# A change to a kernel

A Trainium2 kernel in Tile. Each change is traced through the code before it is run; then its result is given, and at the end why.

## The inputs

From the reference program:

~~~python
D_MODEL = 1024
BATCH = 1
SEQ = 256
DEPTH = 2
GRID_W = 64
CTX_LEN = 256
BRANCH_W = 256
HEAD_DIM = 64
N_BRANCHES = 4
N_MOD = 6
RWKV_HEADS = BRANCH_W // HEAD_DIM
RWKV_DECAY_LORA = 64
RWKV_A_LORA = 64
RWKV_G_LORA = 128
RWKV_COLS = 3 * BRANCH_W + RWKV_DECAY_LORA + RWKV_A_LORA + RWKV_G_LORA
RWKV_SPLITS = (BRANCH_W, 2 * BRANCH_W, 3 * BRANCH_W,
               3 * BRANCH_W + RWKV_DECAY_LORA, 3 * BRANCH_W + RWKV_DECAY_LORA + RWKV_A_LORA)
RWKV_GN_EPS = 64e-5
HYENA_COLS = 3 * BRANCH_W
HYENA_EMB = 33
HYENA_FILTER_HIDDEN = 64
HYENA_FAST_DECAY = 0.3
HYENA_SLOW_DECAY = 1.5
HYENA_TARGET = 1e-2
SCONV_COLS = 3 * BRANCH_W
ATTN_Q_HEADS = BRANCH_W // HEAD_DIM
ATTN_KV_HEADS = 2
Q_W = ATTN_Q_HEADS * HEAD_DIM
KV_W = ATTN_KV_HEADS * HEAD_DIM
ATTN_COLS = Q_W + 2 * KV_W
Q_BLOCK = 128
ROPE_THETA = 10000.0
RMS_EPS = 1e-6
GATE_COLS = N_BRANCHES * D_MODEL
OFF_HYENA = RWKV_COLS
OFF_SCONV = OFF_HYENA + HYENA_COLS
OFF_ATTN = OFF_SCONV + SCONV_COLS
TOP_K = 2
~~~

The reference program's inputs, by name, type and shape:

~~~text
x: float32 [1, 256, 1024]
c: float32 [1, 1024]
ctx: float32 [1, 256, 1024]
c_ctx: float32 [1024]
ada_w: float32 [2, 1024, 6144]
ada_b: float32 [2, 6144]
w_in: float32 [2, 1024, 7168]
rwkv_mu: float32 [2, 1024]
rwkv_w0: float32 [2, 2, 256]
rwkv_w_up: float32 [2, 2, 64, 256]
rwkv_a0: float32 [2, 2, 256]
rwkv_a_up: float32 [2, 2, 64, 256]
rwkv_g_up: float32 [2, 128, 256]
rwkv_k_k: float32 [2, 256]
rwkv_k_a: float32 [2, 256]
rwkv_r_k: float32 [2, 256]
rwkv_lnx_g: float32 [2, 256]
rwkv_lnx_b: float32 [2, 256]
hyena_conv: float32 [2, 3, 768]
hyena_w1: float32 [2, 33, 64]
hyena_b1: float32 [2, 64]
hyena_freq1: float32 [2, 64]
hyena_w2: float32 [2, 64, 64]
hyena_b2: float32 [2, 64]
hyena_freq2: float32 [2, 64]
hyena_w3: float32 [2, 64, 512]
hyena_skip: float32 [2, 256]
sconv_w: float32 [2, 3, 256]
attn_q_norm: float32 [2, 64]
attn_k_norm: float32 [2, 64]
w_branch: float32 [2, 4, 256, 1024]
w_out: float32 [2, 1024, 1024]
ln1_g: float32 [2, 1024]
ln1_b: float32 [2, 1024]
ln2_g: float32 [2, 1024]
ln2_b: float32 [2, 1024]
router_w: float32 [1024, 16]
router_bias: float32 [16]
exp_w1: float32 [2, 16, 1024, 512]
exp_w3: float32 [2, 16, 1024, 512]
exp_w2: float32 [2, 16, 512, 1024]
~~~

## The kernel

This version passes the check below. Parts that the changes do not touch are left out, as marked.

~~~python
import math
from contextlib import ExitStack
import numpy as np
import concourse.bass as bass
import concourse.tile as tile
from concourse import mybir
from concourse.bass import ds
from concourse._compat import with_exitstack
F32 = mybir.dt.float32
F32R = mybir.dt.float32r
I32 = mybir.dt.int32
U8 = mybir.dt.uint8
AF = mybir.ActivationFunctionType
OP = mybir.AluOpType
AX = mybir.AxisListType
D = 1024
# ... lines 17 to 20 left out
DE = 512
IN_COLS = 7168
ALPHA = (2 * DEPTH) ** 0.25
LN_EPS = 1e-6
GN_EPS = 64e-5
RMS_EPS = 1e-6
# ... lines 27 to 38 stand in the diff
        sizes = {0} | {q + 128 * k + 1 for q in set(room[p:]) for k in range(most // 128) if q + 128 * k < most}
        new = {}
        for (top, left), n in best.items():
            for v in sizes:
                if v <= min(top, left):
                    key = (most if p < 2 else v, left - v)
                    new[key] = max(new.get(key, 0), n + max(0, -(-(v - r) // 128)))
        best = new
    return max(best.values())
for _l in range(DEPTH):
    assert most_left(ROOM[_l], (4 - 2 * _l) * T, (2 - _l) * T) <= NOV[_l]
_CO = {}
def host_constants():
    f = np.float32
    cols = {}
    ident = np.eye(128, dtype=f)
    cols["ident"] = ident
# ... lines 56 to 61 left out
    cols["hones"] = hones
    i = np.arange(128)
    cols["tri"] = (i[:, None] < i[None, :]).astype(f)
    cols["ones"] = np.ones((128, 128), f)
# ... lines 66 to 69 left out
    cols["swap"] = sw
    half = 32
    inv = 10000.0 ** (-np.arange(0, half, 2, dtype=np.float64) / half)
    tt = np.arange(T)
    rows, colz = tt // 64, tt % 64
    ang = np.concatenate([rows[:, None] * inv, colz[:, None] * inv], -1)
    angc = np.repeat(ang, 2, axis=1).T
    angc = np.concatenate([angc, angc], 0)
    cols["cos"] = np.cos(angc).astype(f)
    cols["sin"] = np.sin(angc).astype(f)
# ... lines 80 to 82 left out
    cols["cT"] = cm.T.reshape(2, 128, 256).transpose(1, 0, 2).reshape(128, 512).astype(f)
    cols["sT"] = (-sm).T.reshape(2, 128, 256).transpose(1, 0, 2).reshape(128, 512).astype(f)
    cols["ci"] = (cm / 256).reshape(2, 128, 256).transpose(1, 0, 2).reshape(128, 512).astype(f)
    cols["si"] = (-sm / 256).reshape(2, 128, 256).transpose(1, 0, 2).reshape(128, 512).astype(f)
    t01 = np.linspace(0.0, 1.0, T, dtype=f)
    deltas = np.abs(np.linspace(math.log(1e-2) / 1.5, math.log(1e-2) / 0.3, C, dtype=f))
    win = np.exp(-t01[:, None].astype(np.float64) * deltas[None, :].astype(np.float64))
    cols["win"] = win.reshape(2, 128, 256).transpose(1, 0, 2).reshape(128, 512).astype(f)
    wpos = 2.0 * math.pi * np.arange(T, dtype=f)[:, None] / T
    fb = np.linspace(1e-4, 15, 16, dtype=f)[None, :]
    arg = (fb * wpos).astype(f).astype(np.float64)
# ... lines 94 to 96 left out
    cols["zT"] = zt
    cols["pr4"] = np.broadcast_to((4 - np.arange(4)).astype(f), (128, 4))
    cols["pr16"] = np.broadcast_to((16 - np.arange(16)).astype(f), (128, 16))
    cols["iota16"] = np.broadcast_to(np.arange(16).astype(f), (128, 16))
    e = np.zeros((128, 8, 32), f)
    for p in range(128):
        for c in range(8):
            e[p, c, p % 32 // 8 * 8 + c] = 1
    cols["iota"] = np.broadcast_to(np.arange(1, 129).astype(f), (128, 128))
    cols["lead"] = np.broadcast_to((np.array([2e5, 1e5] + [0] * 14) + 15 - np.arange(16)).astype(f), (128, 16))
# ... lines 107 to 113 stand in the diff
        off, parts = 0, []
        for k, v in cols.items():
            if pick(k):
                _CO[k] = (off, v.shape[1])
                off += v.shape[1]
                parts.append(np.asarray(v, f))
        blocks.append(np.ascontiguousarray(np.concatenate(parts, 1)))
# ... lines 121 to 128 left out
    return blocks[0], blocks[1], np.ascontiguousarray(np.concatenate(parts, 1).astype(f))
# ... lines 130 to 133 left out
def backbone(ctx: ExitStack, tc: tile.TileContext, a: dict, out: bass.AP, dbg=None):
    nc = tc.nc
    PE, ACT, DVE, POOL, SP = nc.tensor, nc.scalar, nc.vector, nc.gpsimd, nc.sync
# ... lines 137 to 139 left out
    dr = ctx.enter_context(tc.tile_pool(name="dr", bufs=1, space=bass.MemoryType.DRAM))
    ps = ctx.enter_context(tc.tile_pool(name="ps", bufs=1, space=PSUM))
    cnt = [0]
    def nm(s):
        cnt[0] += 1
        return f"{s}_{cnt[0]}"
    def wt(tag, shape, dt=F32, bufs=1):
        return wk.tile(shape, dt, tag=tag, name=nm(tag), bufs=bufs)
# ... lines 148 to 151 left out
    class Cut:
        def __init__(self, t):
            self.t, self.o = t, 0
        def __call__(self, n, parts=128):
            o = self.o
            self.o += n
            assert self.o <= self.t.shape[1]
# ... lines 159 to 169 left out
    def dump(name, ap):
        if dbg is not None and name in dbg:
# ... lines 172 to 187 left out
    PR = {}
# ... lines 189 to 192 left out
    def params():
# ... lines 194 to 197 left out
        for name, per in (("rwkv_mu", 8), ("rwkv_w0", 4), ("rwkv_a0", 4), ("rwkv_k_k", 2), ("rwkv_k_a", 2),
                          ("rwkv_r_k", 2), ("hyena_conv", 18), ("sconv_w", 6)):
            n = 2 * per
            SP.dma_start(prow[r0:r0 + n, :], rows_ap(a[name], 0, [[128, n], [1, 128]]))
            PR[name] = (r0, per)
            r0 += n
        for name in ("attn_q_norm", "attn_k_norm"):
            for hh in range(2):
                POOL.dma_start(prow[r0:r0 + 2, hh * 64:hh * 64 + 64], rows_ap(a[name], 0, [[64, 2], [1, 64]]))
# ... lines 207 to 212 left out
        assert r0 <= 128
        return prow
    def params_end(prow):
# ... lines 216 to 218 left out
        DVE.tensor_scalar(pd, pc, 0.5, None, op0=OP.mult)
        assert PR["rwkv_mu"] == (0, 8)
# ... lines 221 to 223 left out
    def col(name, l, j, t=pc):
        r, per = PR[name]
        i = r + l * per + j
# ... lines 227 to 238 left out
    def rsqrt(dst, x, n, add, tag="ln", scale=1.0):
        v = wt(f"rsq_v_{tag}", [128, 24 if tag == "at" else 4], bufs=1 if tag == "at" else 2)[:, :n]
# ... lines 241 to 244 left out
        if n <= 4:
            return POOL.tensor_tensor(dst, v, mhalf[:, :n], op=OP.pow).ins
        h = wt(f"rsq_h_{tag}", [128, 24 if tag == "at" else 4], I32, bufs=1 if tag == "at" else 2)[:, :n]
        DVE.tensor_scalar(h, v.bitcast(I32), 1, None, op0=OP.logical_shift_right)
        y = wt(f"rsq_y_{tag}", [128, 24 if tag == "at" else 4], I32, bufs=1 if tag == "at" else 2)[:, :n]
        DVE.tensor_scalar(y, h, -1.0, float(0x5F3759DF), op0=OP.mult, op1=OP.add)
        yf = y.bitcast(F32)
        t = wt(f"rsq_t_{tag}", [128, 24 if tag == "at" else 4], bufs=1 if tag == "at" else 2)[:, :n]
# ... lines 253 to 257 left out
    def split(src, hi, lo):
        first = ACT.activation(hi, src, AF.Copy)
        DVE.tensor_tensor(lo, src, hi.bitcast(F32), op=OP.subtract)
        return first.ins
# ... lines 262 to 283 left out
        PE.matmul(o, lh, rh, start=start, stop=False)
        PE.matmul(o, ll, rh, start=False, stop=False)
        PE.matmul(o, lh, rl, start=False, stop=stop)
# ... lines 287 to 290 left out
        return unit(tag, bufs=2 if tag == "ring" else 1)
# ... lines 292 to 298 left out
    def ada_steps(l, g):
        st = {}
        def fetch(k):
            st[k] = load(a["ada_w"], l * D * 6144 + k * 6144 + 2048 * g, [[8 * 6144, 128], [1, 2048]])
        def step(k):
            if k not in st:
                fetch(k)
# ... lines 306 to 309 left out
            for q in range(4):
                PE.matmul(po[32 * q:32 * q + 32, :], csf[:, 2 * k:2 * k + 32], t[:, 512 * q:512 * q + 512],
                          start=(k == 0), stop=(k == 7), skip_group_check=True)
# ... lines 313 to 329 left out
        if l == 0 and g == 0:
            for k in range(8):
                fetch(k)
        return [lambda k=k: step(k) for k in range(8)]
    pend = []
    def pump(n):
        for _ in range(min(n, len(pend))):
# ... lines 337 to 358 left out
    after = [None]
    def bn_part(st, x, h):
        DVE.bn_stats(st[:, h, :], x[:, 512 * h:512 * h + 512])
    def moments(dst, x, st=None, total=None):
        ag = wt("ln_ag", [128, 3], bufs=4)
        rs = wt("ln_rs", [128, 1], bufs=4)
        if total is None:
            if st is None:
# ... lines 367 to 373 left out
        ACT.activation(dst, x, AF.Square, bias=ag[:, 0:1], accum_out=ag[:, 1:2])
        after[0] = rsqrt(rs, ag[:, 1:2], 1, LN_EPS, scale=1.0 / D)
# ... lines 376 to 379 left out
        ACT.activation(dst, x, AF.Identity, scale=rs, bias=ag[:, 2:3])
    last = {}
    def go(eng, f, behind=None):
        with ExitStack() as st:
            if behind is not None:
                st.enter_context(tc.issue_after(behind))
            r = f()
        last[eng] = r.ins
        return r
    def spread(room, x, total, between):
# ... lines 390 to 392 left out
        go(ACT, lambda: ACT.activation(room, x, AF.Square, bias=ag[:, 0:1], accum_out=ag[:, 1:2]))
        if between is not None:
# ... lines 395 to 398 left out
    def ln_plain(dst, x, on_act, total=None):
# ... lines 400 to 404 left out
    def norm(dst, x, g, b, quick, mo, total=None):
# ... lines 406 to 415 left out
    def load_x(l, tiles):
        us = {}
        for i in tiles:
# ... lines 419 to 423 left out
    def sin_of(dst, x, k):
# ... lines 425 to 427 left out
        c2 = float((np.array([2 * math.pi - c1], np.float32).view(np.uint32) & np.uint32(0xFFFFF000)).view(np.float32)[0])
# ... lines 429 to 433 left out
    def hyena_filter(l):
        A, B = Cut(unit("R7")), Cut(unit("R8"))
# ... lines 436 to 438 left out
        w3, w1, w2, sk, kx = A(512, 64), A(64, 33), A(64, 64), A(256, 1), A(256, 64)
        q.dma_start(w1, a["hyena_w1"][l])
        q.dma_start(w2, a["hyena_w2"][l])
        q.dma_start(w3, a["hyena_w3"][l])
# ... lines 443 to 449 left out
        for j, (w, b, f) in enumerate(((w1, "hyena_b1", "hyena_freq1"), (w2, "hyena_b2", "hyena_freq2"))):
# ... lines 451 to 454 left out
        for tq in range(2):
            q = rps()
            PE.matmul(q, hd[:, tq * 128:tq * 128 + 128], w3, start=True, stop=True)
# ... lines 458 to 476 left out
    def build_hT(l, late=None):
        A = [unit("R9"), unit("TZ")]
        XT = [unit(t).rearrange("p (k c) -> p k c", c=512) for t in (("R0", "R1") if late else ("R4", "R8"))]
        hh, hl = [], []
        def parts():
            hh.extend(big("hA"))
            hl.extend(big("hB"))
        def modulate(k2, tp, src):
            ts_ = slice(tp * 256, tp * 256 + 256)
            m = MCOL[l]
            for j in range(2):
                k = 2 * k2 + j
                x, h, lo = XT[k // 4][:, k % 4, ts_], hh[k // 4][:, k % 4, ts_], hl[k // 4][:, k % 4, ts_]
                c1, c0 = m[:, tp, 1, k:k + 1], m[:, tp, 0, k:k + 1]
# ... lines 491 to 527 left out
    def build_hT1(arrive, second, third, ups):
        A = [unit("R9"), unit("TZ")]
        XT = [unit(t).rearrange("p (k c) -> p k c", c=512) for t in ("R4", "R8")]
        hh, hl = big("hA"), big("hB")
# ... lines 532 to 541 left out
        def modulate(tp, k2):
# ... lines 543 to 548 left out
            for j in range(2):
# ... lines 550 to 552 left out
                c1, c0 = m[:, tp, 1, k:k + 1], m[:, tp, 0, k:k + 1]
# ... lines 554 to 588 left out
        for c0, c1 in zip((n0,) + cuts, cuts + (512,)):
# ... lines 590 to 599 left out
        ACT.activation(dst, src, AF.Copy, scale=col("rwkv_mu", l, blk, pe))
# ... lines 601 to 616 left out
    def rwkv(l, hT, ctx_out):
# ... lines 618 to 675 left out
        def finish():
# ... lines 677 to 679 left out
            for g in range(t0 // 128, 4):
# ... lines 681 to 688 left out
                for h in range(4):
                    hs = slice(h * 64, h * 64 + 64)
# ... lines 691 to 693 left out
                for h in range(4):
                    hs = slice(h * 64, h * 64 + 64)
# ... lines 696 to 709 left out
    def rwkv_pair(l, s, b, emit, kTb, rTb, V, Y, wad, wa, bon, N8, TZ, FZ):
# ... lines 711 to 714 left out
        F = Cut(unit("R4"))
        kkr, kkd, at, lw = F(256), F(256), F(256), F(256)
# ... lines 717 to 723 left out
        hl = slice(2 * b, 2 * b + 2)
        ACT.activation(kkr, k_, AF.Copy, scale=col("rwkv_k_k", l, b))
        ACT.activation(at, k_, AF.Square, scale=col("rwkv_k_k", l, b))
# ... lines 727 to 784 left out
        qs = [rps(), rps()]
# ... lines 786 to 836 left out
        for lev in (levs if True else levs[1:]):
# ... lines 838 to 841 left out
            xs = wt("XS", [128, 8, 64])
            ACT.activation(xs.rearrange("p a b -> p (a b)"), q, AF.Copy)
            for u4 in range(2):
                q = rps()
                for j in range(4):
                    m = 4 * u4 + j
                    for hp in heads:
                        PE.matmul(q[hp, j * 128:j * 128 + 64], xs[hp, m, :], TZ[hp, m, 0, :], start=True, stop=True)
                    for hp in heads:
                        PE.matmul(q[hp, j * 128 + 64:j * 128 + 128], TZ[hp, m, 0, :], xs[hp, m, :],
# ... lines 852 to 859 left out
        xs = wt("XS", [128, 8, 64])
        ACT.activation(xs[lo_], q[lo_].rearrange("p (m t) -> p m t", m=8), AF.Copy)
# ... lines 862 to 865 left out
        for m in range(4):
            PE.matmul(q[lo_, m * 64:m * 64 + 64], TZ[lo_, m, 0, :], xs[lo_, m, :], start=True, stop=True)
        for m in range(4, 8):
            PE.matmul(q[hi_, m * 64 - 256:m * 64 - 192], xs[lo_, m, :], TZ[lo_, m, 0, :], start=True, stop=True)
        ACT.activation(FZ[lo_, 0:4, hi_], q[lo_, :256].rearrange("p (m t) -> p m t", m=4), AF.Copy)
        ACT.activation(FZ[hi_, 4:8, lo_], q[hi_, :256].rearrange("p (m t) -> p m t", m=4), AF.Copy)
        yield
        bs = slice(b * 128, b * 128 + 128)
        for step in range(2):
            for d in range(2):
# ... lines 876 to 879 left out
                gs = slice(g * 128, g * 128 + 128)
# ... lines 881 to 885 left out
                for q, hp in zip(qh, heads):
# ... lines 887 to 890 left out
                for q, hp in zip(qh, heads):
                    if emit:
                        PE.matmul(q[:, 256:384], be[hp, gs], ar[hp, g, 1, :], start=True, stop=True)
                for h, q in enumerate(qh):
# ... lines 895 to 907 left out
                for h in range(2):
                    PE.matmul(q[:, h * 64:h * 64 + 64], am[:, h, :128], Vg[:, h * 64:h * 64 + 64],
                              start=(first or h == 0), stop=first, skip_group_check=True)
                if not first:
                    PE.matmul(q[:, :128], ar[:, g, 0, :], S, start=False, stop=True, skip_group_check=True)
# ... lines 913 to 915 left out
                for h in range(2):
                    hv = slice(h * 64, h * 64 + 64)
                    PE.matmul(q[:, hv], FZ[:, 4 * d + 2 * g + h, :], R[:, hv], start=True, stop=True)
                W = wt("Wn", [128, 128], bufs=2)
                ACT.activation(W, q[:, :128], AF.Copy)
                if update:
# ... lines 922 to 927 left out
                    PE.matmul(q[:, :128], kb[:, 1, :], W, start=False, stop=True)
                if emit:
                    q2 = rps()
                    if not first:
                        PE.matmul(q2[:, :128], ar[:, g, 1, :], S, start=True, stop=False, skip_group_check=True)
                    for h in range(2):
                        hv = slice(h * 64, h * 64 + 64)
                        PE.matmul(q2[:, hv], am[:, h, 128:256], Vg[:, hv], start=first, stop=False,
                                  skip_group_check=True)
                        PE.matmul(q2[:, hv], am[:, h, 256:], W[:, hv], start=False, stop=True, skip_group_check=True)
# ... lines 938 to 949 left out
    def hyena(l, block, n0, kf):
        W_ = 512 - n0
        streams = range(W_ // 256)
        A = Cut(unit("R7"))
        yT = wt("y1", [128, 1024]).rearrange("p (b t) -> p b t", b=2)
        x0 = [A(W_) for _ in range(2)]
        uu = [A(512) for _ in range(2)]
# ... lines 957 to 982 left out
        for s in streams:
# ... lines 984 to 998 left out
            for b in range(2):
                for i, (m, mat, jb) in enumerate(((0, "ci", 0), (0, "ci", 1), (1, "si", 0), (1, "si", 1))):
# ... lines 1001 to 1008 left out
    def sconv(l, block, n0):
        W_ = 512 - n0
        A = Cut(unit("R5"))
        B = A if n0 else Cut(unit("R6"))
        bt = [A(W_) for _ in range(2)]
        ct = [A(W_) for _ in range(2)]
        cv = [B(W_) for _ in range(2)]
# ... lines 1016 to 1029 left out
    def attention(l, hT, ctx_out):
        n0 = 0 if ctx_out else 256
        A, B = Cut(unit("R5")), Cut(unit("R6"))
        kt, qs = A(512), [A(512), A(512)]
# ... lines 1034 to 1057 left out
        for qb in range(2):
            src = proj(w[:, :, qb], hT, n0)
            ACT.activation(tr[:, n0:], src, AF.Square)
            ACT.activation(qs[qb][:, n0:], src, AF.Copy, scale=col("attn_q_norm", l, 0))
# ... lines 1062 to 1068 left out
        rsqrt(rs, s0, 24, RMS_EPS, "at")
        for t in qs + [kt]:
# ... lines 1071 to 1081 left out
        DVE.tensor_tensor(kt, kt, q, op=OP.mult)
        rs8 = s0
        DVE.tensor_scalar(rs8, rs, 0.125, None, op0=OP.mult)
        yT = wt("y3", [128, 1024]).rearrange("p (b t) -> p b t", b=2)
        R = unit("R9")
        PTs = [R[:, :1024], R[:, 1024:], PT.rearrange("p j t -> p (j t)"), wt("y0", [128, 1024])]
        PTs = [t.rearrange("p (j t) -> p j t", j=4) for t in PTs]
        ap2 = [P_, tr]
        for s in ((0, 1) if ctx_out else (1,)):
            nk = 256 * (s + 1)
            for tt in range(2):
                g = 2 * s + tt
                gs = slice(g * 128, g * 128 + 128)
                for qb in range(2):
                    qq = [rps(), rps()]
                    for kv in range(2):
                        kp = slice(64 * kv, 64 * kv + 64)
                        PE.matmul(qq[kv][:, :nk], qs[qb][kp, gs], kt[kp, :nk], start=True, stop=True)
                    for kv, q in enumerate(qq):
# ... lines 1101 to 1113 left out
            for kv in range(2):
                q = ops()
                for j in range(nk // 128):
                    for qb in range(2):
                        PE.matmul(q[64 * qb:64 * qb + 64, :256], V[:, j, 64 * kv:64 * kv + 64], PTs[2 * kv + qb][:, j, :],
                                  start=(j == 0), stop=(j == nk // 128 - 1), skip_group_check=True)
# ... lines 1120 to 1123 left out
    def merge(l, hT, n0, ys, order, finish):
# ... lines 1125 to 1131 left out
        for oi, n in enumerate(order):
# ... lines 1133 to 1146 left out
            for db in range(8):
# ... lines 1148 to 1160 left out
                cs = slice((db % 2) * 128, (db % 2) * 128 + 128)
# ... lines 1162 to 1176 left out
    def out_proj(l, m, n0, tiles, consume):
        mh, ml = m
        for half in range(2):
            wsp = []
            for j in range(2):
                wv = load(a["w_out"], l * D * D + 4 * j * 128 * D + 512 * half, [[D, 128], [128 * D, 4], [1, 512]])
                for x in range(2):
                    u = unit((("R3", "R8", "hA0", "hB0"), ("R8", "R4", "cv0", "cv1"))[half][2 * j + x], F32R)
# ... lines 1185 to 1187 left out
                    wsp.append((hi, lo))
            for i in tiles:
                c0 = i * 128 - n0
                q = acc()
                for k in range(8):
                    hi, lo = wsp[k // 2]
                    mm3(q, (mh[k // 4][:, k % 4, c0:c0 + 128], ml[k // 4][:, k % 4, c0:c0 + 128]), (hi[:, k % 2, :], lo[:, k % 2, :]),
                        k == 0, k == 7)
                consume(i, half, q)
    def places(P, iota, q, nt, n, w):
        return DVE.tensor_tensor(P.rearrange("p i (x t) -> p i x t", x=n),
                                 iota[:, None, None, :w].to_broadcast([128, nt, n, w]),
                                 q[:, :, :, None].to_broadcast([128, nt, n, w]), op=OP.is_equal)
    def gather(P, hh, hl, dst):
        nt = len(hh)
        for k4 in range(2):
            q = ops()
            for j in range(4):
                ks = slice((4 * k4 + j) * 128, (4 * k4 + j) * 128 + 128)
                for i in range(nt):
                    for x, src in enumerate((hh[i], hl[i])):
                        PE.matmul(q[:, j * 128:j * 128 + 128], src[:, ks], P[:, i, :], start=(i == 0 and x == 0),
                                  stop=(i == nt - 1 and x == 1))
            ACT.activation(dst[:, 4 * k4:4 * k4 + 4, :].rearrange("p k t -> p (k t)"), q, AF.Copy)
        return dst
    banks = {"n": 0}
# ... lines 1214 to 1230 stand in the diff
            act = wt("XS", [128, 512])
            ACT.activation(act, p1, AF.Silu)
            if i % 2 == 0:
                aas["n"] += 1
                u = wt(("y2", "y3")[aas["n"] % 2], [128, 1024])
            t = u[:, i % 2 * 512:i % 2 * 512 + 512]
            DVE.tensor_tensor(t.rearrange("p (k c) -> p c k", k=4), act.rearrange("p (c k) -> p c k", k=4),
                              p3.rearrange("p (c k) -> p c k", k=4), op=OP.mult)
            q = ops()
            for jj in range(4):
                PE.transpose(q[:, jj * 128:jj * 128 + 128], t[:, jj * 128:jj * 128 + 128], ident)
            DVE.tensor_copy(t, q)
# ... lines 1243 to 1258 stand in the diff
            for h in range(2):
                ACT.activation(yo[:, h * 512:h * 512 + 512], p[h], AF.Copy)
            ACT.dma_start(d, yo)
    def moe(l, hh, hl, s, nt, crit, closing):
        M1, M2 = Cut(wt("gt", [128, 512], bufs=2)), Cut(wt("gt", [128, 512], bufs=2))
        N_ = nt * 16
        G = 4 * nt
        def te(M):
            return M(N_).rearrange("p (i e) -> p i e", e=16)
        TT = DVE.tensor_tensor
        sel, sm, o1, o2, tmp, oh = [te(M1) for _ in range(6)]
# ... lines 1270 to 1277 stand in the diff
        token = fixed[:, 16:20]
        fixed = [fixed[:, c:c + 16] for c in (0, 20, 36, 52, 68)]
        TT(sel, s, rbias[:, None, :].to_broadcast([128, nt, 16]), op=OP.add)
        v = sel.rearrange("p i (g x y) -> p (i g) x y", g=4, x=2)
        c2 = kk.rearrange("p i (y z) -> p (i y) z", z=2)[:, :2 * G].rearrange("p (x g) z -> p x g z", x=2)
# ... lines 1283 to 1302 left out
        DVE.tensor_reduce(mx, gs, axis=AX.X, op=OP.max)
# ... lines 1304 to 1310 left out
        before = ex
# ... lines 1312 to 1316 left out
        PE.matmul(q[:, :N_], cc("tri"), oh.rearrange("p i e -> p (i e)"), start=True, stop=False, skip_group_check=True)
        PE.matmul(q[:, 16:32], cc("ones"), oh[:, 0], start=False, stop=nt == 2, skip_group_check=True)
        if nt == 4:
            PE.matmul(q[:, 32:64], cc("ones"), before[:, 2:4].rearrange("p i e -> p (i e)"), start=False, stop=True,
                      skip_group_check=True)
# ... lines 1322 to 1328 stand in the diff
            for j in range(tiles):
                if j % 2 == 0:
                    u = unit(("R4", "R8")[xu[0] % 2])
                    xu[0] += 1
                out.append(u[:, j % 2 * D:j % 2 * D + D].rearrange("p (k t) -> p k t", k=8))
            return out
        def rows_of(P):
            q = ops()
            for i in range(nt):
                PE.matmul(q[:, 0:1], P[:, i, :], token[:, i:i + 1], start=(i == 0), stop=(i == nt - 1))
            ix = wt("m_ix", [128, 1], I32, bufs=4)
            DVE.tensor_copy(ix, q[:, 0:1])
            if xu[2] % 2 == 0:
                xu[1] = unit(("hA0", "hA1", "hB0")[xu[2] // 2 % 3])
            t = xu[1][:, xu[2] % 2 * D:xu[2] % 2 * D + D]
            xu[2] += 1
            POOL.indirect_dma_start(out=t, out_offset=None, in_=hrow,
                                    in_offset=bass.IndirectOffsetOnAxis(ap=ix[:, 0:1], axis=0))
            return t
        def turned(t, dst):
            for k4 in range(2):
                q = ops()
                for j in range(4):
                    ks = slice((4 * k4 + j) * 128, (4 * k4 + j) * 128 + 128)
# ... lines 1353 to 1392 stand in the diff
        DVE.tensor_copy(pos, qv)
        DVE.tensor_copy(ct, q[:, 64:80])
        U = wt("y1", [128, 1024]).rearrange("p (x a b) -> p x a b", x=4, b=16)
        key, rank, base, room = ov[:, 0], ov[:, 1:2], ov[:, 2:3], ov[:, 3:4]
        DVE.scalar_tensor_tensor(key, ct, 16.0, fixed[0], op0=OP.mult, op1=OP.add)
# ... lines 1398 to 1408 left out
        qs = wt("Ss", [128, 128], bufs=2)[:, :nt * 16].rearrange("p (i e o) -> p i e o", i=nt, o=1)
        TT(prod, qp[:, :, None, :].to_broadcast([128, nt, 16, 16]), by_place[:, None].to_broadcast([128, nt, 16, 16]),
           op=OP.mult)
        DVE.tensor_reduce(qs, prod, axis=AX.X, op=OP.add)
        qs = qs[:, :, :, 0]
# ... lines 1414 to 1416 left out
        for j, o in enumerate((o1, o2)):
# ... lines 1418 to 1423 left out
        for o, c in ((room, 1), (base, 2)):
# ... lines 1425 to 1429 left out
        TT(over, ct, room[:, 0], op=OP.subtract)
        DVE.tensor_scalar(left, over, 0.5, None, op0=OP.is_gt)
        for k in range(1, (nt * 128 - min(ROOM[l]) + 127) // 128):
# ... lines 1433 to 1437 left out
        TT(ex[:, :NOV[l]], upto[:, None, :].to_broadcast([128, NOV[l], 16]),
           i16[:, :NOV[l], None].to_broadcast([128, NOV[l], 16]), op=OP.is_le)
        DVE.tensor_reduce(exr[:, 16:16 + NOV[l]], ex[:, :NOV[l]], axis=AX.X, op=OP.add)
        DVE.tensor_scalar(exi[:, 16:16 + NOV[l]], exr[:, 16:16 + NOV[l]].rearrange("p a b -> p (a b)"), 15.0, None, op0=OP.min)
        TT(over, upto, left, op=OP.subtract)
        DVE.tensor_scalar(over, over, 128.0, float(XB), op0=OP.mult, op1=OP.add)
        TT(over, over, room[:, 0], op=OP.subtract)
        TT(over, over, base[:, 0], op=OP.subtract)
        TT(kk, pos, room.to_broadcast([128, nt, 16]), op=OP.is_ge)
        TT(kk, kk, over[:, None, :].to_broadcast([128, nt, 16]), op=OP.mult)
        TT(pos, pos, kk, op=OP.add)
        TT(pos, pos, base.to_broadcast([128, nt, 16]), op=OP.add)
        rf = wt("m_rf", [128, nt, 2, 1])
        for j, o in enumerate((o1, o2)):
# ... lines 1452 to 1456 left out
        DVE.tensor_scalar(ro, rf.rearrange("p i j o -> p i (j o)"), 1.0 - XB, None, op0=OP.add)
# ... lines 1458 to 1462 left out
        def half(w, e, x):
            n = a[w].shape[3]
            per = 2048 // n
            if isinstance(e, int):
                t = load(a[w], (l * NE + e) * D * DE + x * 2048, [[4096, 128], [1, 2048]])
            else:
                t = ring()
                SP.dma_start(t.rearrange("p (k c) -> p k c", k=per), a[w][l][ds(e, 1)]
# ... lines 1471 to 1504 stand in the diff
            DVE.tensor_scalar(ro, ro, -128.0, None, op0=OP.add)
            places(P, iota, q2[:, 0], nt, 1, 128)
# ... lines 1507 to 1514 stand in the diff
    hrow = dr.tile([512, D], F32, tag="hrow", name="hrow")
    yd = dr.tile([XB + 128 * max(NOV), D], F32, tag="yd", name="yd")
    load_x(0, (0, 1, 2, 3))
    for l in range(DEPTH):
        ctx_out = l < DEPTH - 1
        n0 = 0 if ctx_out else 256
        tiles = [0, 1, 2, 3] if ctx_out else [2, 3]
        streams = (0, 1) if ctx_out else (1,)
        if l == 0:
# ... lines 1524 to 1526 left out
            ahead.append(win(0, 11))
# ... lines 1528 to 1535 left out
            with tc.issue_after(MCOL["last"].ins):
# ... lines 1537 to 1540 left out
        else:
            order = ExitStack()
            for ins in (last[POOL], gated[0]):
                order.enter_context(tc.issue_after(ins))
# ... lines 1545 to 1552 left out
        if l == 0:
            z = wt("XS", [128, 4, 128]).rearrange("p a b -> p (a b)")
            POOL.memset(z, 0.0)
            for j in range(max(NOV)):
                for h in range(2):
                    POOL.dma_start(yd[XB + j * 128:XB + j * 128 + 128, h * 512:h * 512 + 512], z)
# ... lines 1559 to 1569 left out
        load_x(l, tiles)
        for i in tiles:
# ... lines 1572 to 1575 left out
        sts = {i: wt("ln_st1", [128, 2, 6], bufs=4) for i in tiles}
        def consume(i, half, q):
            hs = slice(512 * half, 512 * half + 512)
            t = TM[:, (nn[0] % 4) * 512:(nn[0] % 4) * 512 + 512]
            nn[0] += 1
            DVE.tensor_tensor(t, q, ga[i // 2][:, hs], op=OP.mult)
            eng = DVE if half == 1 and i == tiles[-1] else POOL
            eng.tensor_tensor(X[i][:, hs], X[i][:, hs], t, op=OP.add)
            bn_part(sts[i], X[i], half)
        out_proj(l, mpair, n0, tiles, consume)
# ... lines 1586 to 1591 left out
        sc_ = wt("m_s", [128, 4, 16])[:, :len(tiles), :]
# ... lines 1593 to 1595 left out
        room = [slots[j] for j in ((1, 1, 3, 0) if ctx_out else (1, 2))]
        hh, hl = [], []
        def parts(ii):
# ... lines 1599 to 1602 left out
            hh.append(h)
            hl.append(lo)
            return POOL.tensor_tensor(lo, slots[ii], h.bitcast(F32), op=OP.subtract)
        q = ops()
        for ii, i in enumerate(tiles):
# ... lines 1608 to 1618 left out
            m_, rs = spread(room[ii], x, total, scaled if room[ii] is not t else None)
            if room[ii] is t:
# ... lines 1621 to 1635 left out
        la = ACT.activation(sc_.rearrange("p i e -> p (i e)"), q[:, :16 * len(tiles)], AF.Tanh, scale=0.5)
        lp = la
        for ii in range(len(hh), len(tiles)):
            lp = parts(ii) or lp
        DVE.tensor_scalar(sc_, sc_, 0.5, 0.5, op0=OP.mult, op1=OP.add)
        rows = {}
        def closing(l=l, streams=streams, rows=rows):
            GF, G2 = unit("ring", bufs=2), unit("ring", bufs=2)
            rows["g"], rows["b"] = bc_row(G2[:, :D], a["ln2_g"], l * D), bc_row(G2[:, D:], a["ln2_b"], l * D)
            for s in streams:
                rows[s] = mod_row(GF[:, s * D:s * D + D], l, s, 5)
            if l == 0:
                rg["tags"], rg["n"] = ("R3",), 0
                ahead.append(win(1, 11))
        ri, gw = moe(l, hh, hl, sc_, len(tiles), (la.ins,) if ctx_out else (la.ins, lp.ins), closing)
        u0, u1 = unit("R0"), unit("R1")
        ups = [(u0[:, :D], u0[:, D:]), (u1[:, :D], u1[:, D:])]
        if ctx_out:
            ups = [(wt("y0", [128, D]), wt("y1", [128, D])), (wt("y2", [128, D]), wt("y3", [128, D]))] + ups
        for ii, i in enumerate(tiles):
            ya, yb = ups[ii]
            for j, t in ((0, ya), (1, yb)):
                POOL.indirect_dma_start(out=t, out_offset=None, in_=yd,
                                        in_offset=bass.IndirectOffsetOnAxis(ap=ri[:, ii, j:j + 1], axis=0))
        def arrive(ii):
            ya, yb = ups[ii]
            before = residual.get(ii - 2)
            gated[:] = [go(ACT, lambda: ACT.activation(ya, ya, AF.Copy, scale=gw[:, 0, ii])).ins]
            go(DVE, lambda: DVE.scalar_tensor_tensor(ya, yb, gw[:, 1, ii], ya, op0=OP.mult, op1=OP.add), before)
            go(DVE, lambda: DVE.tensor_tensor(ya, ya, rows[tiles[ii] // 2], op=OP.mult))
        mos, residual = {}, {}
        gated = []
        def second(ii):
            i, u = tiles[ii], ups[ii][0]
            total = wt("ln_sm", [128, 1], bufs=4)
            residual[ii] = go(DVE, lambda: DVE.scalar_tensor_tensor(X[i], X[i], ALPHA, u, op0=OP.mult, op1=OP.add,
                                                                    accum_out=total)).ins
            ag, rs = mos[ii] = spread(u, X[i], total,
                                      lambda m: DVE.scalar_tensor_tensor(ups[ii][1], X[i], m, rows["g"], op0=OP.add, op1=OP.mult))
        def third(ii):
            i = tiles[ii]
            total = wt("ln_sx", [128, 1], bufs=4)
            go(DVE, lambda: DVE.scalar_tensor_tensor(X[i], ups[ii][1], mos[ii][1], rows["b"], op0=OP.mult, op1=OP.add,
# ... lines 1679 to 1683 left out
        else:
# ... lines 1685 to 1687 left out
            for ii, i in enumerate(tiles):
                third(ii)
                ACT.dma_start(rows_ap(out, (i - 2) * 128 * D, [[D, 128], [1, D]]), X[i])
_INS = ['x', 'c', 'ctx', 'c_ctx', 'ada_w', 'ada_b', 'w_in', 'rwkv_mu', 'rwkv_w0', 'rwkv_w_up', 'rwkv_a0', 'rwkv_a_up',
# ... lines 1692 to 1694 left out
        'router_bias', 'exp_w1', 'exp_w3', 'exp_w2']
# ... lines 1696 to 1711 left out
~~~

## The check

Each version is built for the chip and then run in the instruction-level simulator with its race detector on. The run must end, and the outputs must be finite and agree with the reference within bounds. A version can fail by a data race, a semaphore race, a deadlock, NaN or inf, wrong values, a read of memory that it has not written, or a refusal by the build. The simulator fills memory that was never written with NaN and refuses most reads of bytes that still belong to an earlier tile. Tile gives a tile its slot at its first write; tiles of one tag take their slots in the order in which the code first writes them, while other ready work may be reordered; a deadlock over slots is found when the kernel is built. The race detector takes semaphore waits and drains, with what follows from them, as order. Queue order serves between TensorE's matmuls and transposes, except in the row-tile case below; on another engine it does not order a compute instruction's write after an earlier compute instruction's read, whatever the distance. It also counts as data races, when nothing orders them, two engines on one PSUM bank and 32-partition quadrant, reads included; two matmuls from different row tiles of one tiling mode into one bank and quadrant; and two Pool instructions in which different Q7 cores both read or both write the same 16 partitions, the cores being counted from each operand's start partition. A wait on an engine's compute instruction covers its earlier compute instructions. Most reads of SBUF or PSUM bytes last written under another tensor's name are refused, padding included.

## Change 1, to the kernel above

~~~diff
--- before.py
+++ after.py
@@ -27,12 +27,36 @@
 KAPPA = math.exp(-0.5)
 CUT = 0
 FIN = (1, 1)
-ROOM = ([128, 128, 384, 256, 128, 128] + [64] * 10, [64, 64, 128, 128] + [64] * 12)
-WORK = ([(0, 1, 1), (1, 1, 1), (14, 2, 1), (2, 1, 3), (12, 2, 1), (3, 1, 2), (10, 2, 1), (4, 1, 1), (5, 1, 1),
-         (8, 2, 1), (6, 2, 1)],
-        [(0, 2, 1), (2, 1, 1), (3, 1, 1)] + [(p, 2, 1) for p in range(4, 16, 2)])
-XB = max(sum(r) for r in ROOM)
-NOV = (10, 5)
+PLAN = ([[[(0, 128)]],
+         [[(1, 64), (7, 64)]],
+         [[(2, 128)], [(2, 128)], [(2, 32), (5, 96)]],
+         [[(8, 64), (9, 32), (10, 32)]],
+         [[(3, 128)], [(3, 64), (6, 64)]],
+         [[(4, 96), (14, 32)]],
+         [[(11, 32), (12, 32), (13, 32), (15, 32)]]],
+        [[[(0, 64), (1, 64)]],
+         [[(2, 96), (15, 32)]],
+         [[(3, 64), (4, 64)]],
+         [[(5, 64), (6, 32), (7, 32)]],
+         [[(8, 32), (9, 32), (10, 32), (11, 32)]],
+         [[(12, 32), (13, 32), (14, 64)]]])
+def places_of(plan):
+    room, base, rows, at = [0] * 16, [None] * 16, [], 0
+    for group in plan:
+        rows.append(at)
+        for t in group:
+            c = 0
+            for p, w in t:
+                if base[p] is None:
+                    base[p] = at + c
+                assert base[p] + room[p] == at + c and (w == 128 or c % 32 == w % 32 == 0) and c + w <= 128
+                room[p] += w
+                c += w
+            at += 128
+    return room, base, rows, at
+ROOM, BASE, FIRST, ROWS = zip(*(places_of(p) for p in PLAN))
+XB = max(ROWS)
+NOV = (14, 10)
 def most_left(room, total, most):
     best = {(most, total): 0}
     for p, r in enumerate(room):
@@ -107,7 +131,7 @@
     cols["token"] = (np.arange(4)[None, :] * 128 + np.arange(128)[:, None]).astype(f)
     for l in range(DEPTH):
         cols[f"room{l}"] = np.broadcast_to(np.array(ROOM[l], f), (128, 16))
-        cols[f"base{l}"] = np.broadcast_to((np.cumsum(ROOM[l]) - ROOM[l]).astype(f), (128, 16))
+        cols[f"base{l}"] = np.broadcast_to(np.array(BASE[l], f), (128, 16))
     early = ("win", "zT", "iota", "lead", "token", "room0", "base0", "room1", "base1")
     blocks = []
     for pick in (lambda k: k not in early, lambda k: k in early):
@@ -1214,17 +1238,24 @@
     def xbank():
         banks["n"] += 1
         return (acc, rps, rps, acc, rps, lambda: bank("ada", 1))[banks["n"] % 6]()
-    def expert_in(xs, w1, w3, n):
-        W = 128 // n
+    def strips(t):
+        out, c = [], 0
+        for p, w in t:
+            while w:
+                n = 128 if w == 128 else 64 if w >= 64 and c % 64 == 0 else 32
+                out.append((p, c, n))
+                c, w = c + n, w - n
+        return out
+    def expert_in(xs, w1, w3, group):
         pp = []
         for w in (w1, w3):
             qs = [xbank() for _ in xs]
             for k in range(8):
-                for x in range(n):
-                    c = slice(W * x, W * x + W)
-                    for q, t in zip(qs, xs):
-                        PE.matmul(q[c, :], t[:, k, c], w[x](k), start=(k == 0), stop=(k == 7),
-                                  skip_group_check=n > 1)
+                for q, t, g in zip(qs, xs, group):
+                    for p, c0, n in strips(g):
+                        c = slice(c0, c0 + n)
+                        PE.matmul(q[c, :], t[:, k, c], w[p](k), start=(k == 0), stop=(k == 7),
+                                  skip_group_check=n < 128)
             pp.append(qs)
         aa = []
         for i, (p1, p3) in enumerate(zip(*pp)):
@@ -1243,16 +1274,15 @@
             aa.append(t.rearrange("p (k t) -> p k t", k=4))
         return aa
     aas = {"n": 0}
-    def expert_out(aa, w2, n, ydst):
-        W = 128 // n
+    def expert_out(aa, w2, group, ydst):
         py = [[xbank(), xbank()] for _ in aa]
         for k in range(4):
             for h in range(2):
-                for x in range(n):
-                    c = slice(W * x, W * x + W)
-                    for p, t in zip(py, aa):
-                        PE.matmul(p[h][c, :], t[:, k, c], w2[x](k)[:, h * 512:h * 512 + 512], start=(k == 0),
-                                  stop=(k == 3), skip_group_check=n > 1)
+                for o, t, g in zip(py, aa, group):
+                    for p, c0, n in strips(g):
+                        c = slice(c0, c0 + n)
+                        PE.matmul(o[h][c, :], t[:, k, c], w2[p](k)[:, h * 512:h * 512 + 512], start=(k == 0),
+                                  stop=(k == 3), skip_group_check=n < 128)
         for p, d in zip(py, ydst):
             aas["y"] = aas.get("y", 0) + 1
             yo = wt("y1", [128, 1024]) if aas["y"] % 2 else unit("R7")[:, :1024]
@@ -1270,8 +1300,8 @@
         gs, go = [M1(4 * nt).rearrange("p (i g) -> p i g", g=4) for _ in range(2)]
         qp, pos, kk = te(M2), te(M2), te(M2)
         ct, ov = M1(16), M1(64).rearrange("p (x e) -> p x e", e=16)
-        iota = M2(128)
-        ex = M2(160).rearrange("p (n e) -> p n e", e=16)
+        iota = wt("Wn", [128, 128], bufs=2)
+        ex = M2(240).rearrange("p (n e) -> p n e", e=16)
         POOL.dma_start(iota, a["cse"][:, _CO["iota"][0]:_CO["iota"][0] + 128])
         fixed = wt("Wn", [128, 128], bufs=2)[:, :84]
         POOL.dma_start(fixed, a["cse"][:, _CO["lead"][0]:_CO["lead"][0] + 84])
@@ -1322,7 +1352,7 @@
         PE.matmul(q[:, 64:80], cc("ones"), before[:, nt, :], start=True, stop=True, skip_group_check=True)
         qv = q[:, :N_].rearrange("p (i e) -> p i e", e=16)
         DVE.scalar_tensor_tensor(qp, qv, 1.0, oh, op0=OP.add, op1=OP.mult)
-        work = WORK[l]
+        work = PLAN[l]
         xu = [0, None, 0]
         def room_for(tiles):
             out = []
@@ -1353,40 +1383,40 @@
                     PE.transpose(q[:, j * 128:j * 128 + 128], t[:, ks], ident)
                 ACT.activation(dst[:, 4 * k4:4 * k4 + 4, :].rearrange("p k t -> p (k t)"), q, AF.Copy)
             return dst
+        def choices(g, queue, dt):
+            seen = {}
+            for j, t in enumerate(work[g]):
+                P = wt("y0", [128, 1024], dt)[:, j % 2 * 512:j % 2 * 512 + nt * 128]
+                P = P.rearrange("p (i t) -> p i t", i=nt)
+                c, x = 0, 0
+                while x < len(t):
+                    p, w = t[x]
+                    n = 1
+                    if not seen.get(p):
+                        while x + n < len(t) and t[x + n] == (p + n, w) and not seen.get(p + n):
+                            n += 1
+                    qj = queue[:, :, p:p + n]
+                    if seen.get(p):
+                        qj = wt("m_rq", [128, 2, 4, 2], bufs=1)[:, 0, :nt, :1]
+                        DVE.tensor_scalar(qj, queue[:, :, p:p + 1], float(-seen[p]), None, op0=OP.add)
+                    marks.append(places(P[:, :, c:c + n * w], iota, qj, nt, n, w).ins)
+                    for y in range(n):
+                        seen[p + y] = seen.get(p + y, 0) + w
+                    c, x = c + n * w, x + n
+                assert c == 128
+                yield P
         def chosen_rows(g, queue):
-            p0, n, tiles = work[g]
-            out = []
             if xu[2] % 2:
                 xu[2] += 1
-            for j in range(tiles):
-                P = wt("y0", [128, 1024])[:, j % 2 * 512:j % 2 * 512 + nt * 128]
-                P = P.rearrange("p (i t) -> p i t", i=nt)
-                qj = queue[:, :, p0:p0 + n]
-                if j:
-                    qj = wt("m_rq", [128, 2, 4, 2], bufs=1)[:, 0, :nt, :1]
-                    DVE.tensor_scalar(qj, queue[:, :, p0:p0 + 1], -128.0 * j, None, op0=OP.add)
-                marks.append(places(P, iota, qj, nt, n, 128 // n).ins)
-                out.append(rows_of(P))
-            return out
+            return [rows_of(P) for P in choices(g, queue, F32)]
         def inputs(g, queue):
-            p0, n, tiles = work[g]
-            out = []
-            for j, dst in enumerate(room_for(tiles)):
-                P = wt("y0", [128, 1024], F32R)[:, j % 2 * 512:j % 2 * 512 + nt * 128]
-                P = P.rearrange("p (i t) -> p i t", i=nt)
-                qj = queue[:, :, p0:p0 + n]
-                if j:
-                    qj = wt("m_rq", [128, 2, 4, 2], bufs=1)[:, 0, :nt, :1]
-                    DVE.tensor_scalar(qj, queue[:, :, p0:p0 + 1], -128.0 * j, None, op0=OP.add)
-                marks.append(places(P, iota, qj, nt, n, 128 // n).ins)
-                out.append(gather(P, hh, hl, dst))
-            return out
+            return [gather(P, hh, hl, dst) for P, dst in zip(choices(g, queue, F32R), room_for(len(work[g])))]
         marks = list(crit)
         direct = nt == 2
         if direct:
             xs = inputs(0, qp)
         else:
-            xs = [turned(t, d) for t, d in zip(chosen_rows(0, qp), room_for(work[0][2]))]
+            xs = [turned(t, d) for t, d in zip(chosen_rows(0, qp), room_for(len(work[0])))]
         first = list(marks)
         with tc.issue_after(marks[-1]):
             pump(1)
@@ -1471,34 +1501,35 @@
                              .rearrange("o (p k) c -> p (o k) c", k=2 * per)[:, x * per:(x + 1) * per, :])
             return lambda k: t[:, k % per * n:(k % per + 1) * n]
         def fetch(w, es):
-            hs = [[half(w, e, x) for e in es] for x in range(2)]
+            hs = [{p: half(w, e, x) for p, e in es.items()} for x in range(2)]
             per = D * DE // a[w].shape[3] // 256
-            return [lambda k, j=j: hs[k // per][j](k) for j in range(len(es))]
+            return {p: lambda k, p=p: hs[k // per][p](k) for p in es}
         def expert(x, most=NE - 1):
             return SP.value_load(exi[0:1, x:x + 1], min_val=0, max_val=most)
-        starts = [sum(ROOM[l][:p]) for p in range(16)]
-        for g, (p0, n, tiles) in enumerate(work):
-            es = [p if p < 2 else expert(p) for p in range(p0, p0 + n)]
-            queue = qs if g + 1 < len(work) and work[g + 1][0] > 1 else qp
+        for g, group in enumerate(work):
+            ps_ = sorted({p for t in group for p, _ in t})
+            es = {p: p if p < 2 else expert(p) for p in ps_}
+            queue = qs if g + 1 < len(work) and max(p for t in work[g + 1] for p, _ in t) > 1 else qp
             if not direct and g + 1 < len(work):
                 rows = chosen_rows(g + 1, queue)
             with ExitStack() as order:
                 if g == 0:
                     for mk in first:
                         order.enter_context(tc.issue_after(mk))
-                aa = expert_in(xs, fetch("exp_w1", es), fetch("exp_w3", es), n)
+                aa = expert_in(xs, fetch("exp_w1", es), fetch("exp_w3", es), group)
             if g + 1 < len(work):
                 if direct:
                     xs = inputs(g + 1, queue)
                 else:
-                    xs = [turned(t, d) for t, d in zip(rows, room_for(work[g + 1][2]))]
-            expert_out(aa, fetch("exp_w2", es), n,
-                       [yd[starts[p0] + 128 * j:starts[p0] + 128 * j + 128, :] for j in range(tiles)])
+                    xs = [turned(t, d) for t, d in zip(rows, room_for(len(work[g + 1])))]
+            expert_out(aa, fetch("exp_w2", es), group,
+                       [yd[FIRST[l][g] + 128 * j:FIRST[l][g] + 128 * j + 128, :] for j in range(len(group))])
         closing()
         with tc.For_i(0, nc.values_load(ni[0:1, 0:1], min_val=0, max_val=NOV[l]), 1) as jv:
             ev = SP.value_load(exi[0:1, ds(jv + 16, 1)], min_val=0, max_val=NE - 1)
             rg["tags"], rg["n"] = ("R0", "R1", "R9", "TZ", "R2", "cv0"), 0
-            ws = [fetch(w, [ev]) for w in ("exp_w1", "exp_w3", "exp_w2")]
+            ws = [fetch(w, {0: ev}) for w in ("exp_w1", "exp_w3", "exp_w2")]
+            one = [[(0, 128)]]
             P = wt("y0", [128, 1024], F32R if direct else F32)[:, :nt * 128].rearrange("p (i t) -> p i t", i=nt)
             q2 = wt("m_rq", [128, 2, 4, 2], bufs=1)[:, :, :nt, :1]
             DVE.tensor_copy(q2[:, :, :, 0], ro.rearrange("p i j -> p j i"))
@@ -1507,8 +1538,8 @@
             for i in range(nt):
                 DVE.scalar_tensor_tensor(P[:, i], iota, q2[:, 1, i], P[:, i].bitcast(F32) if direct else P[:, i], op0=OP.is_equal, op1=OP.add)
             dst = room_for(1)[0]
-            aa = expert_in([gather(P, hh, hl, dst) if direct else turned(rows_of(P), dst)], ws[0], ws[1], 1)
-            expert_out(aa, ws[2], 1, [yd[ds(jv * 128 + XB, 128), :]])
+            aa = expert_in([gather(P, hh, hl, dst) if direct else turned(rows_of(P), dst)], ws[0], ws[1], one)
+            expert_out(aa, ws[2], one, [yd[ds(jv * 128 + XB, 128), :]])
         rg["tags"], rg["n"] = ("ring",), 0
         cvr["tags"], cvr["n"] = ("cv0", "cv1"), 0
         return ri, gw
~~~

### Trace

1. The hunks in order.
- Constants: `PLAN` and `places_of` replace `ROOM`/`WORK`; `XB = max(ROWS)`, `NOV = (14, 10)`; these size `yd`, the slices of `exr` and `exi` and the overflow loop.
- `base{l}` comes from `BASE`.
- `strips`, `expert_in`: matmuls into `xbank()` PSUM tiles on partition strips of 128, 64 or 32.
- `expert_out`: the same strips on `py`.
- `iota` moves from `M2` to tag `Wn`, `bufs=2`; `ex` grows from 160 to 240 columns of `M2`.
- `choices` builds `P` (tag `y0`) and `qj` (tag `m_rq`) for both gather paths.
- `fetch` returns a dict per place; up to four experts per group; `yd` rows from `FIRST`.
- The `For_i` body passes `one`.

2. Do the asserts in `places_of` hold? Layer 0: place 2 gets base 256, then 384 and 512 match `base + room`; room 288, place 5 base 544. Place 3 has base 768, room 192; place 6 base 960. Rooms for places 0 to 15: 128, 64, 288, 192, 96, 96, 64, 64, 64, then seven of 32. Tiles: 1+1+3+1+2+1+1 = 10, so 1280 rows. Layer 1: six tiles, 768 rows; rooms 64, 64, 96, 64, 64, 64, 32 up to place 13, 64 at place 14, 32 at place 15. All widths and offsets are multiples of 32 and each tile sums to 128. `XB` = 1280.

3. Does `most_left(...) <= NOV` hold? The line defining `most_left`'s arguments uses `T`, which the reshape to 256 gives as 256.
Layer 0: total 1024, most 512. The first overflow tile of a place costs room+1 tokens. Place 1 costs 65. Places 2 to 15 are non-increasing. A common size of 65 overflows places 6 to 15, ten tiles for 650, but forces places 2 to 5 to hold 260 more: total 975, 11 tiles. With size 33 on places 9 to 15 (231) and on 2 to 8 (231), plus place 1 at 65: 527 tokens, 8 tiles, and 497 left give three more on place 1 and, at 65 each, little else: about 12. With 65 on places 2 to 8 and 33 on 9 to 15: 455+231+65 = 751, 11 tiles, 273 left, two more on place 1: 13. Raising places 2 to 5 to 97 costs 128 for two tiles: 879 tokens, 13 tiles, 145 left, one more on place 1: 14. That meets `NOV[0]` = 14; a fifteenth costs at least 128 and only 17 remain.
Layer 1: total 512. Size 33 on places 2 to 13 costs 396 for 8 tiles, place 14 and 15 add 66 for one: 462, 9 tiles, 50 left. Without 14 and 15: 396+65 = 461, 9 tiles. With both: 527, too many. The bound is 9, at most 10.

4. Does `ex` fit? `M2` holds `qp, pos, kk` at 64 columns each for `nt` = 4: 192 + 240 = 432 of 512. `ex` has 15 rows and `ex[:, :NOV[l]]` needs 14. `exr` and `exi` need 16+14 = 30 columns; their allocation is left out. `i16[:, :14]` fits 16. The zero fill runs over `range(max(NOV))` and `yd` has `XB + 128 * max(NOV)` rows.

5. Does tag `Wn` have room? `iota` and `fixed` take its two slots. `iota` is written by `POOL.dma_start(iota, ...)` under its own name before `places` reads it, and lives to the end of the `For_i` body. `fixed` is read through `token` in `rows_of`, also inside the loop. In layer 0 a third `Wn` tile on which the loop depends would wait for ever. The printed `moe` lines show none: `qs` uses tag `Ss`. The other printed user is `W` in `rwkv_pair`, finished before `moe` of the same layer, and in layer 1 it follows the loop of layer 0. `pump`'s body is partly left out.

6. Are the strips legal? `strips([(2,32),(5,96)])`: (2,0,32); place 5 at c=32 gives 32 since 32 % 64 is not 0, then (5,64,64). `[(4,96),(14,32)]`: (0,64), (64,32), (96,32). `[(12,32),(13,32),(14,64)]`: (0,32), (32,32), (64,64). Every output starts at 0, 32, 64 or 96, which the Trainium skill, "TensorE: Matmul & The Clock Gate", names as the column tile positions. Contraction is 128 partitions, so there is one row tile. Each strip has `start=(k == 0)` on its own quadrants, and the Trainium skill, "PSUM — Partial Sum Buffer", says groups in different quadrants of a bank are independent and matmuls complete in program order. The sums stand.

7. Does `choices` cover `P`? Group 2, layer 0: j=0 n=1, seen[2]=128; j=1 shifts by −128; j=2 shifts by −256 with width 32, then place 5 unshifted, width 96. Group `[(8,64),(9,32),(10,32)]`: place 8 alone as widths differ, then n=2. `[(11..13),(15)]`: n=3, then 1. All reach c=128. The rearrange on `P[:, :, c:c+n*w]` splits only the last axis. Each `P` is consumed by `rows_of` before the generator allocates the next `y0` tile. In `inputs`, `zip` advances `choices` one at a time, and `room_for` is evaluated first but its slot is taken at first write. An unfilled slot has token index 0, a valid row.

8. Is the queue right? Group 1 of layer 0 mixes place 1 with place 7, so `queue = qs`. That needs `qs[:, :, 1]` to equal `qp[:, :, 1]`. The `lead` constant adds 2e5 and 1e5 to experts 0 and 1 in `key`, above 16·512, so they rank at places 0 and 1, and `qs` is the reorder of `qp` by place. `es` uses the integer 1 for that place.

9. Do weight tiles cycle on the ring? `ring` has `bufs=2` for tag `ring`; the rotation `rg["tags"]` during the static groups is set in lines left out. `fetch` writes halves x=0 for every place, then x=1. `per` is 4 for w1, so k=0 to 3 read the x=0 halves of all places in turn. A four-place group needs four x=0 tiles live at once: the k=0 matmul of the third strip precedes, on TensorE, the k=1 matmul of the first strip. With two slots the third tile waits for the first to release after k=3, which sits behind the k=0 matmul that reads the third tile in traced order. The old code had at most n=2, which two slots serve exactly. The end of `moe` sets `rg["tags"] = ("ring",)`; `closing` sets `("R3",)` only after the groups. The printed rotation outside the loop is therefore the single tag `ring`, and `unit(tag, bufs=2 if tag == "ring" else 1)` gives two slots. Tile may reorder ready work, though: the scheduler can issue strip 1's k=1 to 3 before strip 3's k=0 only if no dependency orders them. Both write tile `q` at disjoint partitions. Inside one bank TensorE pairs get queue order. Lines 1458 to 1462, just ahead of `half`, may set a wider rotation and are left out.

10. Remaining places. Layer 0 loads 14 `expert(p)` values, as before. `yd` rows follow `FIRST`, matching `BASE`: group 2 writes 256 to 640.

11. Weighing. Sizes, strips and indices close. The open point is step 9: three and four experts live together against a rotation printed only as two `ring` slots, which points to a slot deadlock at build. Against it, the six tags listed for the loop and the reset line after it suggest `moe` sets its own rotation earlier, and four tags suffice. With the deciding lines unseen, the printed lines prove no fault. The riskiest new access is the mixed-width strip matmul, closed by `start=(k == 0)` per quadrant. The forecast is a pass, with deadlock the next most likely.

Verdict before the run: it passes the check (chance of passing: 62 in 100).

### Result

The version passed the check.

## Why change 1 passed

A near version read memory that it had not written, or went out of bounds:

~~~text
RuntimeError: Attempt to read data for psum tensor ada_1930_12572 (id: 800) accessed memory that's potentially conflicting with
  - ada_1879_12253 (line 185, id: 791)
~~~

From that version to this one:

~~~diff
--- before.py
+++ after.py
@@ -40,5 +40,5 @@
          [[(5, 64), (6, 32), (7, 32)]],
          [[(8, 32), (9, 32), (10, 32), (11, 32)]],
-         [[(12, 32), (13, 32), (14, 32)]]])
+         [[(12, 32), (13, 32), (14, 64)]]])
 def places_of(plan):
     room, base, rows, at = [0] * 16, [None] * 16, [], 0
@@ -1404,6 +1404,5 @@
                         seen[p + y] = seen.get(p + y, 0) + w
                     c, x = c + n * w, x + n
-                if c < 128:
-                    DVE.memset(P[:, :, c:].bitcast(F32) if dt is not F32 else P[:, :, c:], 0.0)
+                assert c == 128
                 yield P
         def chosen_rows(g, queue):
~~~

The weak place is the PSUM read after the strip matmuls. `expert_in` writes only `q[c, :]` for the strips that `strips(g)` returns, while `ACT.activation(act, p1, AF.Silu)`, the read of `p3` and the copy of `p[h]` take all 128 partitions. The rule comes from the check and the message: most reads of bytes that still belong to an earlier tile are refused, these among them. Every `PLAN` tile must therefore sum to 128. `places_of` asserts only `c + w <= 128`; `(14, 64)` makes the last tile 32+32+64, and `assert c == 128` holds every tile to it. The old kernel was covered by `W = 128 // n`.

The near version had `(14, 32)`: 96 partitions written, partitions 96 to 127 left to the bank's earlier tile. Its `DVE.memset` cleared the spare columns of `P`, but no matmul covered that quadrant. If `xbank` is called only in the printed lines, layer 0 makes 44 calls and five groups of layer 1 make 20. Call 65 is then `p1` of the last group, and 65 % 6 = 5 selects `bank("ada", 1)`. So `ada_1930_12572` is likely `p1` read by the Silu, and `ada_1879_12253` likely call 59, an `expert_out` tile. The near version on a chip: not run.

The trace in hindsight. Steps 2, 6 and 7 decided it ("each tile sums to 128", "All reach c=128"), but tied the sum to the plan and to `P` only; no step checked that the whole-tile reads of `p1`, `p3` and `p[h]` need all four quadrants written.

Step 3 is false at "The bound is 9": in layer 1, size 65 on places 2 to 4 and 33 on places 5 to 13 costs 195+297 = 492 tokens and gives 2+8 = 10 tiles, equal to `NOV[1]`. Its "about 12" in layer 0 recounts to 11: 8 tiles and three more on place 1, after which the 113 tokens left reach no other tile; the 14 found later in the step is not affected.

Steps 4, 5 and 9 rested on left-out lines, and step 11's "four tags suffice" was a guess. The result settles that the build found no slot deadlock on the weight rotation or on `Wn`.

To carry over. When matmuls are changed to write a PSUM tile in partition strips of table-driven widths, check that the strips of every table entry cover all partitions that the later engine reads take. Zeroing the spare columns of the SBUF operand does not write a quadrant that no matmul names.
